# A change to a kernel

A Trainium2 kernel in raw Bass. Each change is traced through the code before it is run; then its result is given, and at the end why.

## The inputs

From the reference program:

~~~python
D_MODEL = 1024
BATCH = 1
SEQ = 256
DEPTH = 2
N_A_LAYERS = DEPTH // 2
N_B_LAYERS = DEPTH - N_A_LAYERS
D_FF = 2816
CHUNK = 128
GMLP_HALF = 2 * D_MODEL
GMLP_GROUPS = 16
GMLP_GROUP_DIM = GMLP_HALF // GMLP_GROUPS
N_HEADS = 8
QK_NOPE = 128
QK_ROPE = 64
V_DIM = 128
KV_RANK = 256
Q_RANK = 512
Q_BLOCK = 128
ROPE_THETA = 10000.0
RMS_EPS = 1e-6
LN_EPS = 1e-5
NEG_INF = -1e30
DEPTH_2 = 1
RET_HEADS = 4
RET_DK = 64
RET_DV = 128
RET_QK = RET_HEADS * RET_DK
RET_V = RET_HEADS * RET_DV
FOX_HEADS = 8
FOX_DH = 64
FOX_W = FOX_HEADS * FOX_DH
D_FF_2 = -(-8 * D_MODEL // (3 * 256)) * 256
ROPE_BASE = 10000.0
EPS = 1e-6
IN_SIZES = (RET_QK, RET_QK, RET_V, RET_V, FOX_W, FOX_W, FOX_W, FOX_HEADS, D_MODEL, D_MODEL)
IN_COLS = sum(IN_SIZES)
_drawn_inputs = setup_inputs
def setup_inputs(seed=0):
    out = dict(first_inputs(seed))
    for name, value in second_inputs(seed + 1).items():
        if name != "x":
            out[name + "_2"] = value
    return out
def setup_inputs(seed=0):
    import zlib
    import numpy as np
    out = dict(_drawn_inputs(seed))
    spreads = {}
    factors = {'ffn_post_g': 3.545,
     'mix_pre_g': 2.775,
     'gmlp_ln_g': 6.568,
     'gmlp_ln_b': 6.641,
     'gmlp_b_s': 4.179,
     'kv_norm_g': 4.416,
     'kv_a_norm_g': 4.601,
     'mla_q_norm_g': 8.0,
     'g_mix_2': 6.411,
     'g_ret_norm_2': 8.0,
     'g_fox_q_2': 8.0,
     'g_fox_k_2': 8.0,
     'g_ffn_2': 7.154}
    for name, (base, spread) in spreads.items():
        noise = np.random.default_rng([zlib.crc32(name.encode()), seed]).standard_normal(out[name].shape)
        drawn = base * np.exp(spread * noise) if base else spread * noise
        out[name] = __import__('jax').numpy.asarray(drawn.astype(out[name].dtype))
    for name, factor in factors.items():
        out[name] = (out[name] * factor).astype(out[name].dtype)
    return out
~~~

## The kernel

This version passes the check below. Parts that the changes do not touch are left out, as marked.

~~~python
from contextlib import ExitStack
import math
import numpy as np
import concourse.bass as bass
from concourse import mybir
ALU = mybir.AluOpType
ACT = mybir.ActivationFunctionType
AX_X = mybir.AxisListType.X
F32 = mybir.dt.float32
F32R = mybir.dt.float32r
I32 = mybir.dt.int32
P = 128
BANK = 512
SLOTS = 6
UNIT = 1024
# ... lines 16 to 36 left out
    half = rope // 2
# ... lines 38 to 47 left out
def build(nc, a, out):
    S, D = a["x"].shape[1:]
    TT = S // P
    KC = D // P
    F = a["ffn_w_gate"].shape[-1]
    FT = 256
    NF = F // FT
    HALF = a["gmlp_ln_g"].shape[-1]
    GROUPS = a["gmlp_w_s"].shape[1]
    GD = HALF // GROUPS
    R_KV = a["kv_a_norm_g"].shape[0]
    R_Q = a["mla_q_norm_g"].shape[1]
    ROPE = a["w_dkv"].shape[1] - R_KV
# ... lines 61 to 73 left out
    with ctx:
# ... lines 75 to 77 left out
        def sem(name):
            if name not in sems:
                sems[name] = ctx.enter_context(nc.semaphore(name))
            return sems[name]
# ... lines 82 to 84 left out
        kthi = sb("kthi", [P, 16, S], F32R)
        ktlo = sb("ktlo", [P, 16, S], F32R)
        hthi = sb("hthi", [P, 2, S], F32R)
        htlo = sb("htlo", [P, 2, S], F32R)
# ... lines 89 to 91 left out
        hid = sb("hid", [P, TT, FT])
        ident = sb("ident", [P, P])
        mask = sb("mask", [P, 3 * P])
        gcol = sb("gcol", [P, P])
        half_neg = sb("half_neg", [P, 40])
# ... lines 97 to 101 left out
        ps = ctx.enter_context(nc.psum_tensor("ps", [P, 8, BANK], F32))
        def view(at, *dims):
            n = math.prod(dims)
            v = arena[:, at:at + n]
            names = "abcd"[:len(dims)]
            if len(dims) == 1:
                return v
            return v.rearrange(f"p ({' '.join(names)}) -> p {' '.join(names)}", **dict(zip(names[1:], dims[1:])))
# ... lines 110 to 143 left out
        f_high_low = whi[:, 4, 0:16 * KC].rearrange("p (c n) -> p c n", n=16)
        cos2, sin2 = sb("cos2", [P, TT, RH]), sb("sin2", [P, TT, RH])
# ... lines 146 to 151 stand in the diff
        for names, ap in (
            (("ffn00", "ffn01", "ffn10", "ffn11"), a["ffn_pre_g"].rearrange("l f (c p) -> (l f c) p", p=P)),
            (("mix0", "mix1"), a["mix_pre_g"].rearrange("l (c p) -> (l c) p", p=P)),
# ... lines 155 to 170 left out
        def st(name, n=1):
            if name not in cols:
                cols[name] = (at[0], n)
                at[0] += n
                assert at[0] <= 400
            c, n = cols[name]
            return stat[:, c:c + n]
# ... lines 178 to 183 left out
        def pre(k, t):
            root(f"pre_{k}{t}", 1.0 / D, RMS_EPS)
        def post(k, t, by):
            root(f"post_{k}{t}", 1.0, RMS_EPS / by ** 2, signals=2, halves=2)
            square_scale[f"post_{k}{t}"] = 1.0 / math.sqrt(D) / by
        def after_ffn(k, following):
            post(k, 0, 0.5); post(k, 1, 0.5); pre(following, 0); pre(following, 1)
# ... lines 191 to 217 left out
        slot_used = [sem(f"slot_used{i}") for i in range(SLOTS)]
# ... lines 219 to 234 left out
        def _(sp):
            use = [0] * SLOTS
            def take(s):
                use[s] += 1
                return use[s] - 1
            def load(s, n, first, second):
                if not (isinstance(n, int) and n == 0):
                    sp.wait_ge(lo_done[s], n)
                for dst, src in (first, second):
                    sp.dma_start(dst, src).then_inc(raw_in[s], 16)
# ... lines 245 to 249 left out
            def rows(s, n, w, c):
                wc = w[:, bass.ds(c, 1), :].rearrange("p c n -> p (c n)")
                load(s, n, (raw[:, s, 0:512], wc[:, 0:512]), (raw[:, s, 512:1024], wc[:, 512:1024]))
            def chunked(w):
                return w.rearrange("(c p) n -> p c n", p=P)
            def ffn_first(w_gate, w_up):
# ... lines 256 to 261 stand in the diff
                    rows(4 + f, take(4 + f), down, f)
                for s in range(4):
                    gate_up(s, take(s), gate, up, FT)
                ahead, behind = [n - 1 for n in use[:4]], [n - 1 for n in use[4:]]
                parts = len(between) + 1
                for part in range(parts):
                    with sp.Fori(1 + part * (NF - 2) // parts, 1 + (part + 1) * (NF - 2) // parts) as j:
                        for s in range(4):
                            gate_up(s, j + ahead[s], gate, up, j * FT + FT)
                        for f in range(2):
                            rows(4 + f, j + behind[f], down, j * 2 + f)
                    if part < len(between):
# ... lines 274 to 283 stand in the diff
            def tile512(s, n, w, col):
                load(s, n, (pair(s)[:, 0, :], w[:, 2 * s, bass.ds(col, BANK)]),
                     (pair(s)[:, 1, :], w[:, 2 * s + 1, bass.ds(col, BANK)]))
            def wide(w, col0, tiles):
                base = list(use)
# ... lines 289 to 300 left out
            sp.dma_start(ident[:], a["c_ident"]).then_inc(sem("ident_in"), 16)
            r, n, ap = gain_rows[0]
            sp.dma_start(grow[r:r + n, :], ap).then_inc(sem("early_in"), 16)
            sp.dma_start(freq, a["c_freq"]).then_inc(sem("pos_in"), 16)
            with nc.allow_non_contiguous_dma(reason="256 positions"):
                sp.dma_start(pos_i[:], a["positions"][0].rearrange("(t p) -> p t", p=P)).then_inc(sem("pos_in"), 16)
            sp.dma_start(h[:, 0, :], tokens(0)).then_inc(sem("x_in0"), 16)
            ffn_first(a["ffn_w_gate"][0, 0], a["ffn_w_up"][0, 0])
            sp.dma_start(h[:, 1, :], tokens(1)).then_inc(sem("x_in1"), 16)
            posts = [0]
            def load_post(g):
                k = posts[0]
                if k >= 2:
                    sp.wait_ge(sem("h_new"), 4 * (k - 1))
                sp.dma_start(gpost[:, k % 2, :], g.partition_broadcast(P)).then_inc(sem(f"gpost_in{k % 2}"), 16)
                posts[0] += 1
            def load_ws(half):
                sp.wait_ge(sem("gcol_ready"), 2)
                sp.wait_ge(sem("rope_ready"), 1)
                g = slice(half * GROUPS // 2, (half + 1) * GROUPS // 2)
                sp.dma_start(ws_sb[:, g, :], a["gmlp_w_s"][0, g].rearrange("g t c -> t g c")).then_inc(sem("ws_in"), 16)
            def load_constants():
                sp.dma_start(mask[:], a["c_mask"]).then_inc(sem("mask_in"), 16)
                sp.dma_start(cos2[:], a["c_cos"].rearrange("(t p) d -> p t d", p=P)).then_inc(sem("rope2_in"), 16)
                sp.dma_start(sin2[:], a["c_sin"].rearrange("(t p) d -> p t d", p=P)).then_inc(sem("rope2_in"), 16)
                sp.dma_start(bfor[:], a["b_forget_2"][0].partition_broadcast(P)).then_inc(sem("bfor_in"), 16)
            def load_ln(dst, src, half):
                cut = slice(half * HALF // 2, (half + 1) * HALF // 2)
# ... lines 329 to 399 left out
            for t in range(TT):
                for half in range(2):
                    sp.wait_ge(sem("h_new"), 29 + 2 * t + half)
                    cut = slice(half * BANK, (half + 1) * BANK)
# ... lines 404 to 435 left out
        def _(act):
            use = [0] * SLOTS
            seen = {}
            own = [0]
            def count(name, by=1):
                seen[name] = seen.get(name, 0) + by
                return seen[name]
            def high(s, n, gain=None, width=None, each=None):
                act.wait_ge(raw_in[s], n * 32 + 32)
                if not (isinstance(n, int) and n == 0):
                    act.wait_ge(slot_used[s], n)
                if gain is not None:
                    for c in range(2):
                        cut, k = slice(c * BANK, c * BANK + (width or BANK)), gain_col[gain] + 2 * s + c
# ... lines 450 to 455 left out
            def take(s):
                use[s] += 1
                return use[s] - 1
            def highs(slots, gain=None, width=None):
                for s in slots:
                    high(s, take(s), gain, width)
            def following(gain=None, width=None):
                return lambda s: high(s, take(s), gain, width)
# ... lines 464 to 466 left out
            def tile0():
                act.wait_ge(sem("tile0_done"), count("tile0_done"))
            def ffn_first(name, pre):
                more = following(name)
                act.wait_ge(*rooted(pre + "0"))
                tile0()
                gated_tile(0, pre)
                for s in range(3):
                    more(s)
                act.wait_ge(*rooted(pre + "1"))
                act.wait_ge(slot_used[3], use[3])
                gated_tile(1, pre)
                more(3)
            def ffn_rest(name, pre, then=None):
                base, b = [n - 1 for n in use], seen.get("hid_full", 0)
                def turned_hidden(j):
                    act.wait_ge(sem("hid_full"), j + (b + 1))
# ... lines 484 to 491 stand in the diff
                        high(s, j + base[s], name)
                    act.wait_ge(slot_used[3], j + base[3])
                    for t in range(TT):
                        gated_tile(t, pre)
                    high(3, j + base[3], name)
                    for s in (4, 5):
                        high(s, j + base[s])
# ... lines 499 to 520 stand in the diff
                if sum_before[name]:
                    act.wait_ge(sem("sum_ready"), sum_before[name])
                nc.scalar.activation(sq_out[:, t, 0:src.shape[-1]] if part is None
                                     else sq_out[:, t, part * BANK:(part + 1) * BANK], src, ACT.Square,
                                     scale=square_scale.get(name, 1.0), accum_out=st("s_" + name)[:, part or 0:(part or 0) + 1]).then_inc(sem("sum_ready"), 1)
            def acc_squares(name, t, half):
                if half == 0:
                    act.wait_ge(sem("acc_half"), count("acc_half"))
                squares(ps[:, 2 * t + half, :], f"{name}{t}", t, half)
            def h_squares(name, t):
                count("h_new", 2)
                act.wait_ge(sem("h_new"), seen["h_new"])
                squares(h[:, t, :], f"{name}{t}", t, None)
            def flip_high(t, bank, at=0):
# ... lines 535 to 549 stand in the diff
                h_squares(pre, 1)
            def after_rows(post, pre, done, then):
                then(0)
                then(1)
                if not post:
                    count("tile0_done")
# ... lines 556 to 562 left out
                if post:
                    acc_squares(post, 1, 0)
                flip_high(0, 7, 4)
                if post:
# ... lines 567 to 572 stand in the diff
            def wide(pairs, gain, root, func, dst, then, opening, between=None):
                base = list(use)
                def tile(i, par, more, first=False):
# ... lines 576 to 586 left out
                    act.wait_ge(slot_used[3], i * 2 + (base[3] + par))
# ... lines 588 to 607 left out
            act.wait_ge(sem("x_in0"), 16)
# ... lines 609 to 612 left out
            highs([0, 1, 2, 3], "ffn00")
            act.wait_ge(sem("x_in1"), 16)
# ... lines 615 to 628 stand in the diff
                    nc.scalar.copy(wst[:, 4 * r:4 * r + 4, :].rearrange("p g t -> p (g t)"), ps[:, r, :]
                                   ).then_inc(sem("wst_ready"), 1)
            wide(4, "mix0", "pre_mix0", ACT.Gelu_apprx_tanh, lambda t, c: vu[:, t, bass.ds(c, BANK)], following(), True,
                 spatial_weights)
            highs([4, 5])
            for r in range(GROUPS // 2):
                act.wait_ge(sem("flip_full"), count("flip_full"))
                nc.scalar.copy(kthi[:, 2 * r:2 * r + 2, :].rearrange("p c n -> p (c n)"), ps[:, 6 + r % 2, :]
                               ).then_inc(sem("flip_high"), 1)
                if r >= 2 and r < 7:
# ... lines 639 to 648 stand in the diff
            def ckv_out(t):
                act.wait_ge(*rooted(f"pre_kv{t}"))
                nc.scalar.activation(ckv[:, t, :], ps[:, 4 + t, 0:R_KV + ROPE], ACT.Copy,
# ... lines 652 to 664 left out
            nc.scalar.copy(kthi[:, 8:10, :].rearrange("p c n -> p (c n)"), ps[:, 6, :]).then_inc(sem("flip_high"), 1)
            act.wait_ge(sem("krt_full"), 1)
            nc.scalar.copy(krt, ps[:, 7, 0:S]).then_inc(sem("krt_ready"), 1)
            act.wait_ge(*gate_up_done)
            for t in range(TT):
                gated_tile(t, "pre_kv")
# ... lines 671 to 674 left out
            for half in range(2):
                for b in range(2):
                    act.wait_ge(sem("knt_full"), 2 * half + b + 1)
                    nc.scalar.copy(knt[:, 4 * half + 2 * b:4 * half + 2 * b + 2, :].rearrange("p c n -> p (c n)"),
                                   ps[:, 4 + b, :]).then_inc(sem("knt_ready"), 1)
                if half == 0:
# ... lines 681 to 688 stand in the diff
                act.wait_ge(*rooted(f"pre_mix1{t}"))
# ... lines 690 to 709 left out
            def queries_out(half):
                act.wait_ge(slot_used[UQ[4 * half + 3]], q_uses[half])
# ... lines 712 to 738 left out
            def outputs_high(i):
                act.wait_ge(sem("flip_full"), count("flip_full"))
                nc.scalar.copy(kthi[:, i:i + 2, :].rearrange("p c n -> p (c n)"), ps[:, 7, :]
                               ).then_inc(sem("flip_high"), 1)
            def between_heads(i):
# ... lines 744 to 750 left out
                if i == H - 1:
                    highs(WO[6:8])
            exponentials("mla", MLA_SCALE, p_sb, pt_sb, lambda i, t: st(f"mla_sum{i % 2}", TT)[:, t:t + 1], between_heads)
# ... lines 754 to 763 stand in the diff
                           ).then_inc(hi_done[4], 1)
            take(4)
            f_done = latest(4)
# ... lines 767 to 770 left out
            def mix2_half(n, t):
                if t:
                    act.wait_ge(*latest(3))
# ... lines 774 to 778 left out
            mix2_out(0, 0, ACT.Silu).then_inc(sem("mix_read"), 1)
# ... lines 780 to 782 left out
            act.wait_ge(*latest(3))
            mix2_out(0, 1, ACT.Silu).then_inc(sem("mix_read"), 1)
            more(3)
            for n in range(1, 4):
# ... lines 787 to 793 left out
                act.wait_ge(*latest(3))
# ... lines 795 to 844 left out
                               ).then_inc(sem("flip_high"), 1)
# ... lines 846 to 887 left out
            count("tile0_done")
            flip_high(0, 4)
            flip_high(0, 5, 4)
            flip_high(1, 6)
            flip_high(1, 7, 4)
# ... lines 893 to 900 stand in the diff
            use = [0] * SLOTS
            seen = {}
            own = [0]
            def count(name, by=1):
                seen[name] = seen.get(name, 0) + by
                return seen[name]
# ... lines 907 to 911 left out
            def f32(x):
                return x.bitcast(F32)
            def low(s, n, gain=None, width=None, each=None):
                dve.wait_ge(hi_done[s], n + 1)
                if gain is not None:
                    for c in range(2):
                        cut, k = slice(c * BANK, c * BANK + (width or BANK)), gain_col[gain] + 2 * s + c
# ... lines 919 to 928 left out
            def take(s):
                use[s] += 1
                return use[s] - 1
            def lows(slots, gain=None, width=None):
                for s in slots:
                    low(s, take(s), gain, width)
            def following(gain=None, width=None):
                return lambda s: low(s, take(s), gain, width)
            def gated_tile(t, pre, n):
                dve.wait_ge(sem("silu_done"), n)
                nc.vector.scalar_tensor_tensor(out=hid[:, t, :], in0=ps[:, 4 + t, FT:2 * FT], scalar=st(f"r_{pre}{t}"),
                                               in1=hid[:, t, :], op0=ALU.mult, op1=ALU.mult
                                               ).then_inc(sem("hid_ready"), 1)
            def ffn_first(name, pre):
                more = following(name)
                count("tile0_done")
                gated_tile(0, pre, count("silu_done"))
                for s in range(3):
                    more(s)
                gated_tile(1, pre, count("silu_done"))
                more(3)
            def ffn_rest(name, pre, then=None):
                base, b, b_ht = [n - 1 for n in use], seen["silu_done"] - 2, seen.get("ht_high", 0)
                def turned_hidden(j):
                    dve.wait_ge(sem("ht_high"), j + (b_ht + 1))
                    nc.vector.tensor_tensor(htlo[:].rearrange("p c n -> p (c n)"), ps[:, 6, :],
                                            f32(hthi[:]).rearrange("p c n -> p (c n)"), ALU.subtract
                                            ).then_inc(sem("ht_low"), 1)
# ... lines 957 to 964 stand in the diff
                        low(s, j + base[s], name)
                    for t in range(TT):
                        gated_tile(t, pre, j * 2 + (b + t + 1))
                    low(3, j + base[3], name)
                    for s in (4, 5):
                        low(s, j + base[s])
                    turned_hidden(j)
# ... lines 972 to 991 stand in the diff
                return slot_used[s], use[s]
            def acc_gained(post, k, t, half):
                dve.wait_ge(*sums(f"{post}{t}", half + 1))
                if t == 0 and half == 0:
                    dve.wait_ge(sem(f"gpost_in{k % 2}"), 16 * (k // 2 + 1))
                cut = slice(half * BANK, (half + 1) * BANK)
                mark(nc.vector.tensor_tensor(fg[:, t, cut], ps[:, 2 * t + half, :], gpost[:, k % 2, cut], ALU.mult))
            def renew(name, t):
                dve.wait_ge(*rooted(f"{name}{t}"))
                settle()
                for half in range(2):
                    cut = slice(half * BANK, (half + 1) * BANK)
                    nc.vector.scalar_tensor_tensor(out=h[:, t, cut], in0=fg[:, t, cut], scalar=st(f"r_{name}{t}"),
                                                   in1=h[:, t, cut], op0=ALU.mult, op1=ALU.add).then_inc(sem("h_new"), 1)
            def tile0():
                dve.wait_ge(sem("tile0_done"), count("tile0_done"))
            def flip_low(t, bank, at=0):
                dve.wait_ge(sem("flip_high"), count("flip_high"))
                cut = slice(t * P, (t + 1) * P)
                nc.vector.tensor_tensor(ktlo[:, at:at + 4, cut], ps[:, bank, :].rearrange("p (c n) -> p c n", c=4),
                                        f32(kthi[:, at:at + 4, cut]), ALU.subtract).then_inc(sem("kt_ready"), 1)
            def flip_low_pair(c, bank):
                dve.wait_ge(sem("flip_high"), count("flip_high"))
# ... lines 1015 to 1027 stand in the diff
                flip_low(1, 6)
                flip_low(1, 7, 4)
            def after_rows(post, k, done, then):
                def renewed(t):
                    if post:
                        renew(post, t)
                    else:
                        for half in range(2):
                            cut = slice(half * BANK, (half + 1) * BANK)
# ... lines 1037 to 1041 left out
                    count("tile0_done")
# ... lines 1043 to 1054 left out
                else:
                    dve.wait_ge(*done)
# ... lines 1057 to 1059 left out
            def wide(pairs, gain, then):
                base = list(use)
# ... lines 1062 to 1113 left out
            flip_low(0, 6)
            flip_low(0, 7, 4)
# ... lines 1116 to 1127 stand in the diff
            for k in range(2 * V_TILES):
                if k + 1 < 2 * V_TILES:
                    lows([0, 1, 2, 3], "mix0")
# ... lines 1131 to 1144 left out
                if V_TILES <= k < V_TILES + TT:
                    t = k - V_TILES
                    nc.vector.tensor_scalar(v_sb[:, t, :], v_sb[:, t, :], mv[:, t, 0:1], st("r_ln")[:, t:t + 1],
                                            ALU.subtract, ALU.mult).then_inc(sem("v_normed"), 1)
# ... lines 1149 to 1159 left out
            for r in range(GROUPS // 2):
# ... lines 1161 to 1163 left out
                if r == 0:
                    lows([4, 5])
                if r >= 2 and r < 7:
# ... lines 1167 to 1176 stand in the diff
            count("tile0_done")
            for s in range(3):
# ... lines 1179 to 1200 left out
                gated_tile(t, "pre_kv", count("silu_done"))
# ... lines 1202 to 1206 left out
            for half in range(2):
                dve.wait_ge(*v_done[half])
                nc.vector.tensor_copy(v_mla[:, :, half * 512:(half + 1) * 512], ps[:, 6:8, :]).then_inc(sem("v_read"), 1)
                if half == 0:
# ... lines 1211 to 1218 stand in the diff
            uq_low(1)
            count("tile0_done")
# ... lines 1221 to 1284 left out
                                                      op0=ALU.mult, op1=ALU.add)
            softmax("mla", MLA_SCALE, p_sb, mla_mask, between_heads)
# ... lines 1287 to 1296 stand in the diff
            nc.vector.tensor_tensor(f_raw, f_raw, gcol[:, k:k + KC].unsqueeze(2).to_broadcast([P, KC, 8]), ALU.mult
                                    ).then_inc(sem("f_gained"), 1)
# ... lines 1299 to 1301 left out
            count("tile0_done")
# ... lines 1303 to 1461 left out
            flip_low(1, 7, 4)
            lows(OUT2[4:6])
# ... lines 1464 to 1475 stand in the diff
        @block.tensor
        def _(pe):
            use = [0] * SLOTS
            seen = {}
            def count(name, by=1):
                seen[name] = seen.get(name, 0) + by
                return seen[name]
            def product(dst, lhs, rhs, first, last):
                nc.tensor.matmul(dst, lhs[0], rhs[0], start=first, stop=False)
                nc.tensor.matmul(dst, lhs[0], rhs[1], start=False, stop=False)
                return nc.tensor.matmul(dst, lhs[1], rhs[0], start=False, stop=last)
            def kt(c, t=None):
                cut = slice(0, S) if t is None else slice(t * P, t * P + P)
                return kthi[:, c, cut], ktlo[:, c, cut]
            def ht(c, t):
                return hthi[:, c, t * P:t * P + P], htlo[:, c, t * P:t * P + P]
            def slot(s, cut):
                return cut(whi[:, s, :]), cut(wlo[:, s, :])
            def made(s, n):
                pe.wait_ge(lo_done[s], n + 1)
            def take(s):
                use[s] += 1
                return use[s] - 1
# ... lines 1499 to 1508 left out
            def flip_h(k, t):
                def renewed(b):
                    if k:
                        pe.wait_ge(sem("h_new"), 4 * (k - 1) + 2 * t + b + 1)
                    elif b == 0:
                        pe.wait_ge(sem(f"x_in{t}"), 16)
                flip(t, lambda c, t: h[:, t, c * P:(c + 1) * P], ready=renewed)
# ... lines 1516 to 1524 left out
            def opening(k, n_of, width=BANK):
                base = seen["kt_ready"] - 2
                for t in range(TT):
# ... lines 1528 to 1539 left out
                    if t == 0:
                        ins.then_inc(sem("tile0_done"), 1)
# ... lines 1542 to 1548 left out
            def row_unit(slots, c, last):
# ... lines 1550 to 1553 left out
                ins.then_inc(slot_used[s], 1)
            def end_rows(slots, chunks, k):
                tail = range(chunks - 4, chunks)
                for t in range(TT):
                    for c in tail[:2]:
# ... lines 1559 to 1561 left out
                        if t:
                            ins.then_inc(slot_used[slots[c]], 1)
                    for half in range(2):
                        for c in tail[2:]:
# ... lines 1566 to 1570 left out
                            if t and half:
                                ins.then_inc(slot_used[slots[c]], 1)
                        if half == 0:
                            ins.then_inc(sem("acc_half"), 1)
                    if t == 0:
                        ins.then_inc(sem("tile0_done"), 1)
            def hid_turn(bank, t, at):
                for c in range(2):
                    ins = nc.tensor.transpose(ps[:, bank, at(c):at(c) + P], hid[:, t, c * P:(c + 1) * P], ident[:])
                return ins
            def ffn_first(k):
# ... lines 1582 to 1608 stand in the diff
                        made(s, j + base[s])
                        for c in range(2):
# ... lines 1611 to 1613 left out
                        if t:
                            ins.then_inc(slot_used[s], 1)
                    return ins
                pe.wait_ge(sem("hid_ready"), b + 1)
# ... lines 1618 to 1620 left out
                down(0, first=True)
                hid_flip(1)
                with pe.Fori(2, NF - 1) as j:
# ... lines 1624 to 1653 stand in the diff
                    pe.wait_ge(sem("wide_read"), i * 2 + (b + par + 1))
                    if first:
                        opening(k, lambda s: base[s])
# ... lines 1657 to 1672 left out
            flip_h(0, 0)
            pe.wait_ge(sem("gcol_ready"), 1)
            ffn_first(0)
# ... lines 1676 to 1683 stand in the diff
                    turn(r, lambda c: ws_sb[:, 4 * r + c, :]).then_inc(sem("wst_full"), 1)
# ... lines 1685 to 1693 left out
            def gmlp_out(r):
                pe.wait_ge(sem("kt_ready"), kt_base + r + 1)
                for c in (2 * r, 2 * r + 1):
# ... lines 1697 to 1700 left out
                    ins.then_inc(slot_used[s], 1)
# ... lines 1702 to 1717 left out
            pe.wait_ge(sem("kt_ready"), kt_base + GROUPS // 2)
# ... lines 1719 to 1726 stand in the diff
            pe.wait_ge(sem("ckv_ready"), TT)
# ... lines 1728 to 1741 left out
            pe.wait_ge(sem("hid_ready"), seen["hid_ready"] + TT)
            for half in range(2):
# ... lines 1744 to 1757 left out
                for t in range(TT):
                    for c, s in enumerate(units):
                        ins = product(ps[:, 6 + t, :], kt(8 + c, t),
                                      slot(s, lambda x: x.rearrange("p (h n) -> p h n", h=4)[:, :, P:2 * P]), c == 0, c == 1)
                        if t == TT - 1:
# ... lines 1763 to 1770 stand in the diff
            for t in range(TT):
                pe.wait_ge(sem("qlat_ready"), t + 1)
                flip(t, lambda c, t: qlat[:, t, c * P:(c + 1) * P], (6 + t,))
            pe.wait_ge(sem("kt_ready"), seen["kt_ready"])
# ... lines 1775 to 1784 left out
            def q_nope(half, b):
                units = UQ[4 * half:4 * half + 4]
                for e in range(2):
                    at_ = (2 * b + e) * QW
                    for c, s in enumerate(units):
                        ins = product(ps[:, NOPE_BANK[half][b], e * S:(e + 1) * S], slot(s, lambda x: x[:, at_:at_ + P]), kt(c),
                                      c == 0, c == 3)
                        if b and e:
                            ins.then_inc(slot_used[s], 1)
# ... lines 1794 to 1855 left out
            attention("mla", mla_scores, mla_output, p_sb, "mla_p_ready", pt_sb, mla_out)
# ... lines 1857 to 1864 stand in the diff
            def mix2_tile(n):
# ... lines 1866 to 1870 left out
            def mix2_half(n, t):
                pe.wait_ge(sem("mix_read"), 2 * (n - (2 if n < 7 else 1)) + t + 1)
                for s in range(4):
# ... lines 1874 to 1878 left out
                    if t:
                        ins.then_inc(slot_used[s], 1)
# ... lines 1881 to 1896 left out
            ins.then_inc(slot_used[4], 1)
# ... lines 1898 to 2036 left out
                    ins.then_inc(sem("tile0_done"), 1)
# ... lines 2038 to 2066 left out
~~~

## The check

Each version is built for the chip and then run in the instruction-level simulator with its race detector on. The run must end, and the outputs must be finite and agree with the reference within bounds. A version can fail by a data race, a semaphore race, a deadlock, NaN or inf, wrong values, a read of memory that it has not written, or a refusal by the build. The simulator fills memory that was never written with NaN and refuses most reads of bytes that still belong to an earlier tile.

## Change 1, to the kernel above

~~~diff
--- before.py
+++ after.py
@@ -146,6 +146,9 @@
         bfor = sb("bfor", [P, 8])
         logf, cum = view(o + 5888, 3, TT * 8), view(o + 5936, TT, 8)
         ncumt = view(o + 5632, S)[0:8]
+        def extra(k):
+            return view(1152 if k < 2 else 5248, 2, UNIT)
+        xhi, xlo = (x[:, 8:16, :].rearrange("p (f c) n -> p f (c n)", f=2) for x in (kthi, ktlo))
         gain_col = {}
         gain_rows = []
         row = 0
@@ -256,6 +259,7 @@
                 gate, up = chunked(w_gate), chunked(w_up)
                 for s in range(4):
                     gate_up(s, take(s), gate, up, 0)
+            ffns = [0]
             def ffn_rest(w_gate, w_up, w_down, between=(), following=None):
                 gate, up, down = chunked(w_gate), chunked(w_up), chunked(w_down)
                 for f in range(2):
@@ -274,10 +278,14 @@
                         between[part]()
                 for s in range(SLOTS):
                     use[s] += NF - 2
+                xraw = extra(ffns[0])
+                ffns[0] += 1
+                for f in range(2):
+                    for half in range(2):
+                        cut = slice(half * BANK, (half + 1) * BANK)
+                        sp.dma_start(xraw[:, f, cut], down[:, 2 * NF - 2 + f, cut]).then_inc(sem(f"end_in{f}"), 16)
                 if following:
                     following()
-                for f in range(2):
-                    rows(4 + f, take(4 + f), down, 2 * NF - 2 + f)
             def ffn(w_gate, w_up, w_down, between=(), following=None):
                 ffn_first(w_gate, w_up)
                 ffn_rest(w_gate, w_up, w_down, between, following)
@@ -484,8 +492,13 @@
                     nc.scalar.copy(hthi[:].rearrange("p c n -> p (c n)"), ps[:, 6, :]).then_inc(sem("ht_high"), 1)
                 def turned_tile(t):
                     act.wait_ge(sem("hid_full"), b + NF + t)
-                    nc.scalar.copy(hthi[:, :, t * P:(t + 1) * P], ps[:, 6 + t, 0:2 * P].rearrange("p (c n) -> p c n", c=2)
-                                   ).then_inc(sem("ht_high"), 1)
+                    cut = slice(t * P, (t + 1) * P)
+                    if t == 0:
+                        nc.scalar.copy(hthi[:, :, cut], ps[:, 6, 0:2 * P].rearrange("p (c n) -> p c n", c=2)
+                                       ).then_inc(sem("ht_high"), 1)
+                    for f in range(2 * t):
+                        act.wait_ge(*latest(4 + f))
+                        nc.scalar.copy(hthi[:, f, cut], ps[:, 6 + f, 0:P]).then_inc(sem("ht_high"), 1)
                 turned_hidden(0)
                 with act.Fori(1, NF - 1) as j:
                     for s in range(3):
@@ -499,22 +512,26 @@
                     turned_hidden(j)
                 for s in range(SLOTS):
                     use[s] += NF - 2
+                n = count("ffns")
+                xraw = extra(n - 1)
+                for f in range(2):
+                    act.wait_ge(sem(f"end_in{f}"), 32 * n)
+                    nc.scalar.copy(xhi[:, f, :], xraw[:, f, :]).then_inc(sem("x_high"), 1)
                 tile0()
                 gated_tile(0, pre)
-                highs([4])
                 turned_tile(0)
-                highs([5])
                 last = slot_used[3], use[3]
                 if then:
                     for s in range(2):
                         then(s)
                 act.wait_ge(*last)
                 gated_tile(1, pre)
-                if then:
-                    for s in (2, 3):
-                        then(s)
-                turned_tile(1)
                 count("hid_full", NF + 1)
+                if not then:
+                    turned_tile(1)
+                    return None
+                then(2)
+                return lambda: turned_tile(1), lambda: then(3)
             def latest(s):
                 return slot_used[s], use[s]
             def squares(src, name, t, part):
@@ -535,15 +552,17 @@
                 act.wait_ge(sem("flip_full"), count("flip_full"))
                 nc.scalar.copy(kthi[:, at:at + 4, t * P:(t + 1) * P], ps[:, bank, :].rearrange("p (c n) -> p c n", c=4)
                                ).then_inc(sem("flip_high"), 1)
-            def after_ffn(post, pre, done):
+            def after_ffn(post, pre, rest):
                 acc_squares(post, 0, 0)
                 tile0()
                 acc_squares(post, 0, 1)
+                for later in rest:
+                    later()
                 acc_squares(post, 1, 0)
                 flip_high(0, 6)
-                act.wait_ge(*done)
+                flip_high(0, 7, 4)
+                act.wait_ge(sem("down_done"), count("down_done"))
                 acc_squares(post, 1, 1)
-                flip_high(0, 7, 4)
                 h_squares(pre, 0)
                 flip_high(1, 6)
                 flip_high(1, 7, 4)
@@ -567,6 +586,7 @@
                     act.wait_ge(*done)
                     acc_squares(post, 1, 1)
                 h_squares(pre, 0)
+                nc.scalar.activation(st("table"), half_neg[:, 0:1], ACT.Silu)
                 flip_high(1, 6)
                 flip_high(1, 7, 4)
                 h_squares(pre, 1)
@@ -615,14 +635,14 @@
             squares(h[:, 1, :], "pre_ffn001", 1, None)
             flip_high(1, 6)
             flip_high(1, 7, 4)
+            ffn_first("ffn00", "pre_ffn00")
             highs([4, 5])
-            ffn_first("ffn00", "pre_ffn00")
             act.wait_ge(sem("ang_ready"), 2)
             nc.scalar.activation(rcos[:], turns, ACT.Sin)
             nc.scalar.activation(rsin[:], red, ACT.Sin).then_inc(sem("rope_ready"), 1)
             act.wait_ge(sem("gcol_ready"), 2)
-            ffn_rest("ffn00", "pre_ffn00", following("mix0"))
-            after_ffn("post_ffn00", "pre_mix0", latest(5))
+            rest = ffn_rest("ffn00", "pre_ffn00", following("mix0"))
+            after_ffn("post_ffn00", "pre_mix0", rest)
             def spatial_weights():
                 for r in range(GROUPS // 4):
                     act.wait_ge(sem("wst_full"), r + 1)
@@ -639,10 +659,10 @@
                     highs(W_OUT[2 * r + 2:2 * r + 4])
             done = latest(W_OUT[-1])
             after_rows("post_mix0", "pre_ffn01", done, following("ffn01"))
+            ffn_first("ffn01", "pre_ffn01")
             highs([4, 5])
-            ffn_first("ffn01", "pre_ffn01")
-            ffn_rest("ffn01", "pre_ffn01", following("kv", R_KV + ROPE))
-            after_ffn("post_ffn01", "pre_kv", latest(5))
+            rest = ffn_rest("ffn01", "pre_ffn01", following("kv", R_KV + ROPE))
+            after_ffn("post_ffn01", "pre_kv", rest)
             more = following("ffn10")
             def ukv_high(i):
                 high(UKV[i], take(UKV[i]), width=UNIT, each=gain_col["kva"] + i % 2)
@@ -681,8 +701,8 @@
                     highs([4, 5])
             more(2)
             more(3)
-            ffn_rest("ffn10", "pre_kv", following("mix1"))
-            after_ffn("post_ffn10", "pre_mix1", latest(5))
+            rest = ffn_rest("ffn10", "pre_kv", following("mix1"))
+            after_ffn("post_ffn10", "pre_mix1", rest)
             def uq_high(i):
                 high(UQ[i], take(UQ[i]), width=768, each=gain_col["q"] + i % 4)
             def q_out(t):
@@ -754,10 +774,10 @@
             outputs_high(H - 2)
             done = latest(WO[-1])
             after_rows("post_mix1", "pre_ffn11", done, following("ffn11"))
+            ffn_first("ffn11", "pre_ffn11")
             highs([4, 5])
-            ffn_first("ffn11", "pre_ffn11")
-            ffn_rest("ffn11", "pre_ffn11", following("mix2"))
-            after_ffn("post_ffn11", "pre_mix2", latest(5))
+            rest = ffn_rest("ffn11", "pre_ffn11", following("mix2"))
+            after_ffn("post_ffn11", "pre_mix2", rest)
             act.wait_ge(sem("f_gained"), 1)
             act.wait_ge(*latest(4))
             nc.scalar.copy(f_high_low[:, :, 0:8], raw[:, 4, 0:8 * KC].rearrange("p (c n) -> p c n", c=KC)
@@ -893,8 +913,8 @@
             highs(OUT2[4:6])
             highs(OUT2[6:8])
             after_rows(None, "pre_ffn2", None, following("ffn2"))
+            ffn_first("ffn2", "pre_ffn2")
             highs([4, 5])
-            ffn_first("ffn2", "pre_ffn2")
             ffn_rest("ffn2", "pre_ffn2")
         @block.vector
         def _(dve):
@@ -957,8 +977,13 @@
                 def turned_tile(t):
                     dve.wait_ge(sem("ht_high"), b_ht + NF + t)
                     cut = slice(t * P, (t + 1) * P)
-                    nc.vector.tensor_tensor(htlo[:, :, cut], ps[:, 6 + t, 0:2 * P].rearrange("p (c n) -> p c n", c=2),
-                                            f32(hthi[:, :, cut]), ALU.subtract).then_inc(sem("ht_low"), 1)
+                    if t == 0:
+                        nc.vector.tensor_tensor(htlo[:, :, cut], ps[:, 6, 0:2 * P].rearrange("p (c n) -> p c n", c=2),
+                                                f32(hthi[:, :, cut]), ALU.subtract).then_inc(sem("ht_low"), 1)
+                    for f in range(2 * t):
+                        dve.wait_ge(sem("ht_high"), b_ht + NF + 1 + f)
+                        nc.vector.tensor_tensor(htlo[:, f, cut], ps[:, 6 + f, 0:P], f32(hthi[:, f, cut]),
+                                                ALU.subtract).then_inc(sem("ht_low"), 1)
                 turned_hidden(0)
                 with dve.Fori(1, NF - 1) as j:
                     for s in range(3):
@@ -972,20 +997,25 @@
                 for s in range(SLOTS):
                     use[s] += NF - 2
                 count("silu_done", 2 * (NF - 2))
+                n = count("ffns")
+                xraw = extra(n - 1)
+                for f in range(2):
+                    dve.wait_ge(sem("x_high"), 2 * n - 1 + f)
+                    nc.vector.tensor_tensor(xlo[:, f, :], xraw[:, f, :], f32(xhi[:, f, :]), ALU.subtract
+                                            ).then_inc(sem("x_low"), 1)
                 count("tile0_done")
                 gated_tile(0, pre, count("silu_done"))
-                lows([4])
                 turned_tile(0)
-                lows([5])
                 if then:
                     for s in range(2):
                         then(s)
                 gated_tile(1, pre, count("silu_done"))
-                if then:
-                    for s in (2, 3):
-                        then(s)
-                turned_tile(1)
-                count("ht_high", NF + 1)
+                count("ht_high", NF + 2)
+                if not then:
+                    turned_tile(1)
+                    return None
+                then(2)
+                return lambda: turned_tile(1), lambda: then(3)
             def acc(t):
                 return ps[:, 2 * t:2 * t + 2, :].rearrange("p a b -> p (a b)")
             def latest(s):
@@ -1015,13 +1045,15 @@
                 nc.vector.tensor_tensor(ktlo[:, c:c + 2, :].rearrange("p c n -> p (c n)"), ps[:, bank, :],
                                         f32(kthi[:, c:c + 2, :]).rearrange("p c n -> p (c n)"), ALU.subtract
                                         ).then_inc(sem("kt_ready"), 1)
-            def after_ffn(post, k, done):
+            def after_ffn(post, k, rest):
                 count("tile0_done")
                 acc_gained(post, k, 0, 0)
+                rest[0]()
                 acc_gained(post, k, 0, 1)
                 renew(post, 0)
+                rest[1]()
+                acc_gained(post, k, 1, 0)
                 flip_low(0, 6)
-                acc_gained(post, k, 1, 0)
                 flip_low(0, 7, 4)
                 acc_gained(post, k, 1, 1)
                 renew(post, 1)
@@ -1116,12 +1148,12 @@
             lows([0, 1, 2, 3], "ffn00")
             flip_low(1, 6)
             flip_low(1, 7, 4)
+            ffn_first("ffn00", "pre_ffn00")
             lows([4, 5])
-            ffn_first("ffn00", "pre_ffn00")
             dve.wait_ge(sem("gcol_full"), 2)
             nc.vector.tensor_copy(gcol[:, early_rows:row], ps[:, 7, 0:row - early_rows]).then_inc(sem("gcol_ready"), 1)
-            ffn_rest("ffn00", "pre_ffn00", following("mix0"))
-            after_ffn("post_ffn00", 0, latest(5))
+            rest = ffn_rest("ffn00", "pre_ffn00", following("mix0"))
+            after_ffn("post_ffn00", 0, rest)
             count("tile0_done")
             mv = st("mv", 16).rearrange("p (k two) -> p k two", two=2)
             V_TILES = HALF // BANK
@@ -1167,10 +1199,10 @@
                     lows(W_OUT[2 * r + 2:2 * r + 4])
             done = latest(W_OUT[-1])
             after_rows("post_mix0", 1, done, following("ffn01"))
+            ffn_first("ffn01", "pre_ffn01")
             lows([4, 5])
-            ffn_first("ffn01", "pre_ffn01")
-            ffn_rest("ffn01", "pre_ffn01", following("kv", R_KV + ROPE))
-            after_ffn("post_ffn01", 2, latest(5))
+            rest = ffn_rest("ffn01", "pre_ffn01", following("kv", R_KV + ROPE))
+            after_ffn("post_ffn01", 2, rest)
             more = following("ffn10")
             def ukv_low(i):
                 low(UKV[i], take(UKV[i]), width=UNIT, each=gain_col["kva"] + i % 2)
@@ -1211,8 +1243,8 @@
                     lows([4, 5])
             more(2)
             more(3)
-            ffn_rest("ffn10", "pre_kv", following("mix1"))
-            after_ffn("post_ffn10", 3, latest(5))
+            rest = ffn_rest("ffn10", "pre_kv", following("mix1"))
+            after_ffn("post_ffn10", 3, rest)
             def uq_low(i):
                 low(UQ[i], take(UQ[i]), width=768, each=gain_col["q"] + i % 4)
             uq_low(0)
@@ -1287,10 +1319,10 @@
             flip_low_pair(H - 2, 7)
             done = latest(WO[-1])
             after_rows("post_mix1", 4, done, following("ffn11"))
+            ffn_first("ffn11", "pre_ffn11")
             lows([4, 5])
-            ffn_first("ffn11", "pre_ffn11")
-            ffn_rest("ffn11", "pre_ffn11", following("mix2"))
-            after_ffn("post_ffn11", 5, latest(5))
+            rest = ffn_rest("ffn11", "pre_ffn11", following("mix2"))
+            after_ffn("post_ffn11", 5, rest)
             dve.wait_ge(raw_in[4], 32 * use[4] + 32)
             f_raw = raw[:, 4, 0:8 * KC].rearrange("p (c n) -> p c n", c=KC)
             k = gain_col["mix2"]
@@ -1464,12 +1496,15 @@
             lows(OUT2[6:8])
             done = latest(OUT2[7])
             after_rows(None, None, done, following("ffn2"))
+            ffn_first("ffn2", "pre_ffn2")
             lows([4, 5])
-            ffn_first("ffn2", "pre_ffn2")
             ffn_rest("ffn2", "pre_ffn2")
-            for t, done in enumerate(((sem("tile0_done"), count("tile0_done")), latest(5))):
-                dve.wait_ge(*done)
+            for t, done in enumerate(((sem("tile0_done"), count("tile0_done")), (sem("down_done"), 5))):
                 for half in range(2):
+                    if half == 0:
+                        dve.wait_ge(sem("acc_half"), 2 * 7 + t + 1)
+                    else:
+                        dve.wait_ge(*done)
                     cut = slice(half * BANK, (half + 1) * BANK)
                     nc.vector.tensor_tensor(h[:, t, cut], ps[:, 2 * t + half, :], h[:, t, cut], ALU.add
                                             ).then_inc(sem("h_new"), 1)
@@ -1582,27 +1617,27 @@
                 opening(k, lambda s: use[s])
                 for s in range(4):
                     take(s)
-            def ffn_rest():
-                b, b_ht = seen.get("hid_ready", 0), seen.get("hid_full", 0)
+            def ffn_rest(following=None):
+                b, b_ht = seen.get("hid_ready", 0), seen.get("ht_low", 0)
                 base = [n - 1 for n in use[:4]] + use[4:]
                 def hid_flip(j):
                     pe.wait_ge(sem("hid_ready"), j * 2 + (b + 2))
                     for t in range(TT):
                         ins = hid_turn(6, t, lambda c: c * S + t * P)
                     ins.then_inc(sem("hid_full"), 1)
-                def down_half(f, t, half, last, first=False):
+                def down_half(f, t, half, first=False):
                     rhs = slot(4 + f, lambda x: x[:, half * BANK:(half + 1) * BANK])
-                    return product(ps[:, 2 * t + half, :], ht(f, t), rhs, first and f == 0, last and f == 1)
-                def down_chunk(f, t, last, first=False):
+                    return product(ps[:, 2 * t + half, :], ht(f, t), rhs, first and f == 0, False)
+                def down_chunk(f, t, first=False):
                     for half in range(2):
-                        ins = down_half(f, t, half, last, first)
+                        ins = down_half(f, t, half, first)
                     return ins
                 def down(j, first=False):
                     pe.wait_ge(sem("ht_low"), j + (b_ht + 1))
                     for f in range(2):
                         made(4 + f, j + base[4 + f])
                         for t in range(TT):
-                            ins = down_chunk(f, t, False, first)
+                            ins = down_chunk(f, t, first)
                         ins.then_inc(slot_used[4 + f], 1)
                 def gate_up(j, t):
                     for s in range(4):
@@ -1624,30 +1659,41 @@
                     tile_product(lambda s: j + base[s])
                     down(j - 1)
                     hid_flip(j)
-                last = NF - 1
+                last, n = NF - 1, count("ffns")
+                def last_half(t, half):
+                    cut = slice(half * BANK, (half + 1) * BANK)
+                    for f in range(2):
+                        if t and not half:
+                            pe.wait_ge(sem("ht_low"), b_ht + NF + 1 + f)
+                        ins = product(ps[:, 2 * t + half, :], ht(f, t), (xhi[:, f, cut], xlo[:, f, cut]), False, f == 1)
+                    return ins
                 gate_up(last, 0).then_inc(sem("tile0_done"), 1)
-                down(last - 1)
+                pe.wait_ge(sem("ht_low"), last + b_ht)
+                for f in range(2):
+                    made(4 + f, last - 1 + base[4 + f])
+                    down_chunk(f, 0)
                 pe.wait_ge(sem("hid_ready"), b + 2 * last + 1)
                 hid_turn(6, 0, lambda c: c * P).then_inc(sem("hid_full"), 1)
                 gate_up(last, 1)
                 pe.wait_ge(sem("ht_low"), b_ht + NF)
+                pe.wait_ge(sem("x_low"), 2 * n)
+                last_half(0, 0).then_inc(sem("acc_half"), 1)
+                last_half(0, 1).then_inc(sem("tile0_done"), 1)
+                pe.wait_ge(sem("hid_ready"), b + 2 * NF)
+                for c in range(2):
+                    ins = nc.tensor.transpose(ps[:, 6 + c, 0:P], hid[:, 1, c * P:(c + 1) * P], ident[:])
+                ins.then_inc(sem("hid_full"), 1)
                 for f in range(2):
-                    made(4 + f, last + base[4 + f])
-                down_half(0, 0, 0, True)
-                down_half(1, 0, 0, True).then_inc(sem("acc_half"), 1)
-                pe.wait_ge(sem("hid_ready"), b + 2 * NF)
-                hid_turn(7, 1, lambda c: c * P).then_inc(sem("hid_full"), 1)
-                down_half(0, 0, 1, True)
-                down_half(1, 0, 1, True).then_inc(sem("tile0_done"), 1)
-                pe.wait_ge(sem("ht_low"), b_ht + NF + 1)
-                down_half(0, 1, 0, True)
-                down_half(1, 1, 0, True).then_inc(sem("acc_half"), 1)
-                down_half(0, 1, 1, True).then_inc(slot_used[4], 1)
-                down_half(1, 1, 1, True).then_inc(slot_used[5], 1)
+                    down_chunk(f, 1).then_inc(slot_used[4 + f], 1)
+                last_half(1, 0).then_inc(sem("acc_half"), 1)
+                if following:
+                    flip_h(following, 0)
+                last_half(1, 1).then_inc(sem("down_done"), 1)
                 for s in range(SLOTS):
-                    use[s] += NF - 1 + (s >= 4)
+                    use[s] += NF - 1
                 count("hid_ready", 2 * NF)
                 count("hid_full", NF + 1)
+                count("ht_low", NF + 2)
             def wide(pairs, k=None, between=None):
                 base, b = list(use), seen.get("wide_read", 0)
                 def tile(i, par, first=False):
@@ -1676,8 +1722,7 @@
             pe.wait_ge(sem("late_in"), 16 * (len(gain_rows) - 1))
             late = row - early_rows
             nc.tensor.transpose(ps[:, 7, 0:late], grow_late[0:late, :], ident[0:late, 0:late]).then_inc(sem("gcol_full"), 1)
-            ffn_rest()
-            flip_h(1, 0)
+            ffn_rest(1)
             def spatial_weights():
                 pe.wait_ge(sem("ws_masked"), 1)
                 for r in range(GROUPS // 4):
@@ -1719,8 +1764,7 @@
             count("kt_ready", GROUPS // 2)
             end_rows(W_OUT, GROUPS, 2)
             ffn_first(2)
-            ffn_rest()
-            flip_h(3, 0)
+            ffn_rest(3)
             opening(3, lambda s: use[s], width=R_KV + ROPE)
             for s in range(4):
                 take(s)
@@ -1763,8 +1807,7 @@
                             ins.then_inc(slot_used[s], 1)
             pe.wait_ge(sem("knt_ready"), 4)
             pe.wait_ge(sem("v_read"), 2)
-            ffn_rest()
-            flip_h(4, 0)
+            ffn_rest(4)
             opening(4, lambda s: use[s])
             for s in range(4):
                 take(s)
@@ -1857,8 +1900,7 @@
             pe.wait_ge(sem("kt_ready"), count("kt_ready", H // 2))
             end_rows(WO, H, 5)
             ffn_first(5)
-            ffn_rest()
-            flip_h(6, 0)
+            ffn_rest(6)
             opening(6, lambda s: use[s])
             for s in range(4):
                 take(s)
~~~

### Trace

1. The diff, hunk by hunk.
- Shared: `extra(k)` is a 2x1024 arena view at 1152 (k<2) or 5248. `xhi`/`xlo` are kthi/ktlo chunks 8..15.
- SP: the last down rows leave slots 4/5 for four DMAs into `xraw`, on `end_in0/1`.
- ACT `ffn_rest`: xhi copies (`x_high`), tile 1 split over banks 6 and 7, two closures returned. `after_ffn`: reordered, with `down_done`. `after_rows`: a Silu into `st("table")`. Callers: `highs([4, 5])` now follows `ffn_first`.
- DVE: mirrors this with `x_low`, ht_high count NF+2, closures. The final add waits on `acc_half` and `down_done`.
- PE: `last_half`, a split last down, an early `flip_h`, and ht_low counted separately.

2. Units in slots 4/5. F=2816 and FT=256 give NF=11. SP takes one unit and adds `use[s] += NF - 2`, making 10. ACT and DVE take one through `highs`/`lows` and add 9, also 10. PE increments slot_used[4] in down(0)..down(8), nine times, and once in `down_chunk(f, 1).then_inc(slot_used[4 + f], 1)`: 10, and `use[s] += NF - 1` is 10. For slots 0..3, 1+10 on PE equals 1+1+9 elsewhere less the following tile's take: PE ffn_first takes 1 and adds 10 = 11, while ACT has 1+9 plus the following tile's `then`. The last gate_up unit must be counted.

3. That last line needs care. ACT's `ffn_rest` base is `n - 1`, and the unit for j=1 is made inside the loop at j=1..9. Together with the opening this gives units 0..9, and before the change `then` followed immediately. PE consumes unit 0 in `ffn_first`, so its base is use-1, and the last j is 10. ACT's opening needs a unit more only if the omitted callers take it. `highs([0, 1, 2, 3], "ffn00")` precedes `ffn_first`, whose `more(s)` takes unit 1. Hence 2+9=11, as PE. For slots 4/5 only one unit precedes the loop, so 10 stands.

4. hid_full, ht_high, ht_low. PE turns hid for j=0..9 (10 increments), tile 0 (11), tile 1 (12). ACT waits b+11+t, giving 11 and 12, and counts 12. ACT increments ht_high 10+1+2=13 times. DVE waits 11 for tile 0, then 12 and 13, and counts 13. ht_low reaches 13, and PE's base is `seen.get("ht_low", 0)` with `count("ht_low", NF + 2)`. The second feed-forward therefore starts at 13, not at hid_full's 12. `b` and `b_ht` are bound before the counts, so the deferred closures keep the old bases.

5. Does the late closure overwrite hthi while the previous tile is still read? The tile 0 columns are rewritten after hid_full 11, and PE issued `down_chunk(f, 0)` before that transpose. Matmuls complete in program order, as the Trainium skill says under TensorE. The tile 1 columns are guarded by `act.wait_ge(*latest(4 + f))` =10, fired by the tile 1 product of the old data. DVE's htlo write waits on the matching ht_high. use[4] does not move between return and call, since `then` touches only slots 0..3.

6. PSUM banks. Tile 1 transposes write banks 6 and 7. Bank 6 was read for tile 0; PE has waited ht_low 11, after DVE's read, which itself followed ACT's. ACT on bank 7 and DVE on bank 6 are separate banks. `flip_h(following, 0)` reuses 6/7 after `last_half(1, 0)` waited ht_low 12 and 13. Bank 3's accumulation stays open across the flip, but a start flag clears only its own bank. Bank 2 is read after acc_half while PE writes bank 3.

7. Can the early flip deadlock? PE at last_half(0,0) needs x_low 2n. DVE produces it from x_high, and ACT from end_in 32n (two DMAs of 16 per f per feed-forward). Then:
- ACT squares banks 0 and 1, turns tile 1, and runs `then(3)`.
- DVE runs acc_gained(0,0), then rest[0], which meets ACT's ht_high.
- PE gets ht_low 13 and fires acc_half.
- DVE runs acc_gained(0,1), renews tile 0 (h_new +2), then rest[1] with hi_done[3] already raised by ACT.
- PE flips on h_new 1 and 2 (following=1), ACT copies both flips before `down_done`, and PE runs last_half(1,1).
- ACT squares (1,1), and DVE proceeds.

No engine waits for something behind its own wait. acc_gained(1,0) needs only the first sum, and squares issue order is unchanged, so `sum_before` holds.

8. Moved `highs([4, 5])`: PE needs slot 4 first in down(0), after ffn_first. SP loads rows 4/5 without waiting on that engine order, and DVE mirrors the move.

9. xhi/xlo: 4 chunks of 256 is 1024, the shape of xraw[:, f]. Earlier PE reads of chunks 8..15 (gmlp rows and kv 8:10 among them) precede the loop, and ACT writes after hid_full of j=9. Flips in after_ffn write chunks 0..7 only, so last_half(1,1) still reads intact rows. The later writes to 8.. come after ACT waited `down_done`. The operands are F32R in SBUF, as with slot tiles. DVE reads SBUF only, both inputs at partition 0.

10. xraw: SP issues after its loop, whose last loads wait on lo_done, so DVE is well into the loop. Which arena data lies at 1152..3200 or 5248..7296 in each phase is in omitted lines, as is what `following()` loads. No printed line places a live view there; `ncumt` and `logf` sit at `o + 5632` and beyond with `o` omitted. The next DMA on the same region comes a whole phase after x_low.

11. The table activation writes its own `stat` column, reads half_neg (whose writer is omitted) after several root waits, and nobody reads the result. One more column must fit under 400; the total is omitted.

12. The final wait is `2 * 7 + t + 1`. Four earlier feed-forwards give 8, and `end_rows` for W_OUT and WO gives 4. OUT2 must give 2. Its call is omitted, but ACT counts tile0_done once before its last flips and once in `after_rows(None, ...)`. One loose increment plus one from end_rows matches that, so 14 is coherent. t=0 waits 15 and t=1 waits 16, both produced. down_done reaches 5 after five feed-forwards. In the last one `then` is None, so both tiles turn inline and PE skips the flip.

13. Weighing: every printed count and ordering closes. The riskiest new access is ACT's rewrite of hthi's tile 1 half, closed by `act.wait_ge(*latest(4 + f))`. The remaining doubt is the arena placement and the constant 7. The forecast is a pass.

Verdict before the run: it passes the check (chance of passing: 77 in 100).

### Result

The version passed the check. It also gave the right result on a Trainium2 chip.

## Why change 1 passed

A near version failed with a semaphore race:

~~~text
SemaphoreRace: Activation (I-1881) waits for semaphore $127 x_in0 >= 32, which can be met by SP (I-361) (incremented it to 32) and also by SP (I-362) (incremented it to 48): on hardware the wait may pass after either.
~~~

From that version to this one:

~~~diff
--- before.py
+++ after.py
@@ -284,5 +284,5 @@
                     for half in range(2):
                         cut = slice(half * BANK, (half + 1) * BANK)
-                        sp.dma_start(xraw[:, f, cut], down[:, 2 * NF - 2 + f, cut]).then_inc(sem(f"x_in{f}"), 16)
+                        sp.dma_start(xraw[:, f, cut], down[:, 2 * NF - 2 + f, cut]).then_inc(sem(f"end_in{f}"), 16)
                 if following:
                     following()
@@ -499,5 +499,5 @@
                     for f in range(2 * t):
                         act.wait_ge(*latest(4 + f))
-                        nc.scalar.copy(hthi[:, f, cut], ps[:, 7, f * P:(f + 1) * P]).then_inc(sem("ht_high"), 1)
+                        nc.scalar.copy(hthi[:, f, cut], ps[:, 6 + f, 0:P]).then_inc(sem("ht_high"), 1)
                 turned_hidden(0)
                 with act.Fori(1, NF - 1) as j:
@@ -516,5 +516,5 @@
                 xraw = extra(n - 1)
                 for f in range(2):
-                    act.wait_ge(sem(f"x_in{f}"), 32 * n)
+                    act.wait_ge(sem(f"end_in{f}"), 32 * n)
                     nc.scalar.copy(xhi[:, f, :], xraw[:, f, :]).then_inc(sem("x_high"), 1)
                 tile0()
@@ -983,5 +983,5 @@
                     for f in range(2 * t):
                         dve.wait_ge(sem("ht_high"), b_ht + NF + 1 + f)
-                        nc.vector.tensor_tensor(htlo[:, f, cut], ps[:, 7, f * P:(f + 1) * P], f32(hthi[:, f, cut]),
+                        nc.vector.tensor_tensor(htlo[:, f, cut], ps[:, 6 + f, 0:P], f32(hthi[:, f, cut]),
                                                 ALU.subtract).then_inc(sem("ht_low"), 1)
                 turned_hidden(0)
@@ -1681,5 +1681,7 @@
                 last_half(0, 1).then_inc(sem("tile0_done"), 1)
                 pe.wait_ge(sem("hid_ready"), b + 2 * NF)
-                hid_turn(7, 1, lambda c: c * P).then_inc(sem("hid_full"), 1)
+                for c in range(2):
+                    ins = nc.tensor.transpose(ps[:, 6 + c, 0:P], hid[:, 1, c * P:(c + 1) * P], ident[:])
+                ins.then_inc(sem("hid_full"), 1)
                 for f in range(2):
                     down_chunk(f, 1).then_inc(slot_used[4 + f], 1)
~~~

The easiest place to break is the hand-over of the last down rows. SP issues two DMAs for each `f`, both incrementing `end_in{f}` by 16, and ACT copies after `act.wait_ge(sem(f"end_in{f}"), 32 * n)`. Printed increments of that semaphore come only from these DMAs, so in feed-forward n the threshold 32n is the full sum: 32 in the first, 64 in the second.

The near version put them on `x_in{f}`, which the load of `h[:, f, :]` had already raised to 16. The two row DMAs then raise it to 32 and 48, while ACT waits for 32. That is the message's pair: I-361 raises it to 32, I-362 to 48. Either may finish first, so ACT could copy a row of `xraw` of which one half had not landed. The decisive rule is in the message. The Trainium skill's page "DMA: Bandwidth & Descriptors" agrees: DMAs on one queue are not ordered in completion, and a partial count does not say which bytes landed. Waiting for the full sum of both DMAs leaves nothing to choose between.

The early `flip_h(following, 0)` also holds: the `h_new` it waits for comes from DVE's renewal of tile 0, which needs nothing that ACT does after its wait for `down_done`.

The trace in hindsight. The forecast was right. Step 7 decided it, with "ACT from end_in 32n (two DMAs of 16 per f per feed-forward)"; the recount gives 2 x 16 = 32. It did not ask whether anything else increments that semaphore; the printed lines show nothing else. Steps 2 and 3 miscount slots 0..3 on the way. Step 2 gives ACT "1+9 plus the following tile's `then`" and step 3 first says "units 0..9", but `more(s)` in `ffn_first` makes unit 1 and the loop makes units 2..10. That is 11 units without `then`, as the end of step 3 has it. Steps 10 and 11 rested on left-out arena, `half_neg` and column lines, and step 12 guessed the OUT2 call behind the constant `2 * 7`. The pass settles these for the check: no clash at 1152 or 5248, `stat` within 400, and waits of 15 and 16 that are met. The right result on the chip supports it there.

To carry over. When several DMAs feed one wait, add up every increment the semaphore has ever received, including a single load at the start, and check that the threshold equals the full sum after the last DMA needed.
